# A change to a kernel

A Trainium2 kernel in raw Bass. Each change is traced through the code before it is run; then its result is given, and at the end why.

## The inputs

From the reference program:

~~~python
D_MODEL = 1024
BATCH = 1
SEQ = 256
DEPTH = 2
HEAD_DIM = 64
ATTN_SCALE = HEAD_DIM ** -0.5
SWA_HEADS = D_MODEL // 128
SWA_KV_HEADS = SWA_HEADS // 4
SWA_GROUP = SWA_HEADS // SWA_KV_HEADS
SWA_WINDOW = 128
SWA_BLOCK = 128
SC_WIDTH = D_MODEL // 2
SC_KSIZE = 3
MOBA_HEADS = D_MODEL // 128
MOBA_BLOCK = 256
MOBA_TOPK = 3
MOBA_QCHUNK = 32
N_ALIBI_HEADS = SWA_HEADS + MOBA_HEADS
FFN_HIDDEN = -(-8 * D_MODEL // (3 * 256)) * 256
ALPHA = (2 * DEPTH) ** 0.25
BETA = (8 * DEPTH) ** -0.25
LN_EPS = 1e-5
A_Q = SWA_HEADS * HEAD_DIM
A_KV = SWA_KV_HEADS * HEAD_DIM
C_QKV = MOBA_HEADS * HEAD_DIM
PROJ_SIZES = (A_Q, A_KV, A_KV,
              SC_WIDTH, SC_WIDTH, SC_WIDTH,
              C_QKV, C_QKV, C_QKV,
              D_MODEL, D_MODEL, D_MODEL)
PROJ_SPLITS = tuple(int(s) for s in np.cumsum(PROJ_SIZES)[:-1])
PROJ_WIDTH = int(sum(PROJ_SIZES))
CTX_LEN = 256
GRID_W = 64
EPS = 1e-6
HALF = 0.5
D_FF = 2816
N_ADA = 9
CONV_CH = 384
CONV_K = 31
N_HEADS = 8
def setup_inputs(seed=0):
    out = dict(first_inputs(seed))
    for name, value in second_inputs(seed + 1).items():
        if name != "x":
            out[name + "_2"] = value
    return out
def setup_inputs(seed=0):
    import zlib
    import numpy as np
    out = dict(_drawn_inputs(seed))
    spreads = {}
    factors = {'attn_sinks': 8.0,
     'ctx_2': 4.66,
     'g_ffn1_2': 8.0,
     'g_mix_2': 8.0,
     'b_dw_2': 32.433,
     'ln_g_conv_2': 46.503,
     'ln_b_conv_2': 51.507,
     'b_pw_conv_2': 32.049,
     'g_qnorm_2': 8.0,
     'w_uq_2': 2.749,
     'g_kvnorm_2': 8.0,
     'b_fourier_2': 31.445,
     'b_bgate_2': 24.105,
     'g_ffn2_2': 8.0,
     'g_final_2': 7.764}
    for name, (base, spread) in spreads.items():
        noise = np.random.default_rng([zlib.crc32(name.encode()), seed]).standard_normal(out[name].shape)
        drawn = base * np.exp(spread * noise) if base else spread * noise
        out[name] = jnp.asarray(drawn.astype(out[name].dtype))
    for name, factor in factors.items():
        out[name] = (out[name] * factor).astype(out[name].dtype)
    return out
~~~

## The kernel

This version passes the check below. Parts that the changes do not touch are left out, as marked.

~~~python
from contextlib import ExitStack
import numpy as np
import concourse.bass as bass
from concourse import mybir
ALU = mybir.AluOpType
ACT = mybir.ActivationFunctionType
F32 = mybir.dt.float32
F32R = mybir.dt.float32r
AX_X = mybir.AxisListType.X
P = 128
L = 2
D = 1024
DT = D // P
S = 256
QT = S // P
HD = 64
H = 8
FF = 2816
FT = FF // P
CHUNKS = [8, 8, FT - 16]
CHUNKS2 = [8, FT - 16, 8]
EARLY = 12
ALPHA = (2 * L) ** 0.25
BESIDE_UNITS = 36
GROUP = 4
GROUP_AT = [0, 7, 14, 21]
CONV_AT = {12: 0, 13: 1, 19: 2, 20: 3, 26: 4, 28: 5}
CONV_HIGH_AT = 27
# ... lines 29 to 34 stand in the diff
AHEAD = 3
SLOT = 8 * P
NADA = 9
CT = 3
TAPS = 31
PAD = TAPS // 2
ROPE = 32
QK = HD + ROPE
QLT, KVT = 3, 2
FG = 4
SLOPES = [2.0 ** (-8.0 * (i + 1.0) / (2 * H)) for i in range(2 * H)]
ADA_TILES = L * NADA * DT
BESIDE = {"up00": 1, "up01": 2, "up02": 2, "up10": 1, "up11": 1, "up12": 1, "fup100": 1, "fdown100": 1, "fup101": 4,
          "fdown101": 3, "fup102": 4, "fup200": 3, "fdown200": 4, "fup201": 4, "fup202": 4, "fup110": 4, "fdown110": 4,
          "fup111": 4, "fup112": 3}
CTX, LATENT, BOTH = (0, S), (S, 2 * S), (0, 2 * S)
MIX = [[(j, CTX) for j in range(EARLY)] + [(j, LATENT) for j in range(EARLY)] + [(j, BOTH) for j in range(EARLY, 16)],
       [(j, LATENT) for j in (0, 1, 3, 4, 5, 6, 7, 8)] + [(0, CTX), (1, CTX), (2, BOTH)] +
       [(j, LATENT) for j in range(9, 16)]]
LATENTS_IN = [EARLY + 5, 10]
class Follow:
    def __init__(self, sum_, root, inverse, spread, tiles):
        self.sum, self.root, self.inverse, self.spread, self.tiles = sum_, root, inverse, spread, tiles
DOWN = Follow(1, 2, 1, 2, {2: [0], 3: [1, 2], 4: [3], 5: [4, 5], 6: [6], 7: [7]})
UP = Follow(3, 3, 4, 5, {5: [0], 6: [1], 7: [2], 8: [3], 9: [4], 10: [5], 11: [6, 7]})
INTO = Follow(3, 3, 3, 5, {5: [0], 6: [1], 7: [2], 8: [3], 9: [4], 10: [5], 11: [6, 7]})
INTO_LAST = Follow(2, 2, 2, 4, {4: [0, 1], 5: [2, 3], 6: [4, 5], 7: [6, 7]})
def stages():
# ... lines 63 to 74 left out
    for l in range(L):
# ... lines 76 to 79 left out
        out.append((f"bm{l}", [8, 4, 8, 4, 8, CT] * DT))
# ... lines 81 to 83 left out
def passes():
    order = []
    for name, units in stages():
# ... lines 87 to 93 left out
        elif name[:3] == "mix":
            order.append((name, [every[j] for j, _ in MIX[int(name[3])]]))
# ... lines 96 to 103 left out
class Plan:
    def __init__(self):
        self.start, self.count, self.kt, self.offset = {}, {}, [], []
        size, place, at = {}, {}, 0
# ... lines 108 to 117 left out
        self.ada, at, loads = {}, 0, [0] * 4
# ... lines 119 to 127 left out
    def ada_iterations(self, tiles):
        return sum(e < tiles for e in self.ada_end) + 1
    def freed(self, u):
        return u // SLOTS
class Tally:
    def __init__(self, eng, sem):
        self.eng, self.sem, self.n, self.per, self.it = eng, sem, 0, 0, 0
    def add(self, ins, k=1):
        ins.then_inc(self.sem, k)
        self.n += k
        return ins
    def wait(self, k=0):
        self.n += k
        self.eng.wait_ge(self.sem, self.n + self.per * self.it)
    def enter(self, it, per):
        self.it, self.per, self.at = it, per, self.n
    def leave(self, iters):
        assert self.n - self.at == self.per, (self.sem, self.n - self.at, self.per)
        self.n += self.per * (iters - 1)
        self.it = self.per = 0
def repeat(eng, iters, body, tallies):
# ... lines 149 to 153 left out
    with eng.Fori(0, iters) as i:
# ... lines 155 to 157 left out
        for t, _ in tallies:
            t.leave(iters)
def columns(parts):
    out, at = {}, 0
# ... lines 162 to 167 left out
PAR2, NPAR2 = columns([("g_ffn1", L * DT), ("g_mix", L * DT), ("g_ffn2", L * DT), ("w_dw", L * TAPS * CT),
                       ("b_dw", L * CT), ("ln_g", L * CT), ("ln_b", L * CT), ("b_pw", L * DT),
# ... lines 170 to 175 left out
def program(nc, xT, ctxT, w_stream, w_ada, c_d, par1_d, par2_d, cst0_d, cst1_d, cst2_d, dft_d, out):
    plan = Plan()
    U = plan.start
    T2 = 2 * S
    with ExitStack() as ctx:
        def sem(name):
            return ctx.enter_context(nc.semaphore(name))
# ... lines 183 to 207 left out
        vpad = sb(two, "vpad", [P, CT, 2, S + 2 * PAD])
        acc = sb(two, "acc", [P, CT, T2])
# ... lines 210 to 245 left out
        ychi = over("ychi", VCONV, [P, CT, T2], F32R)
        csquares = over("csquares", VCONV, [P, CT, T2], F32)
# ... lines 248 to 255 left out
        banks = [ctx.enter_context(nc.psum_tensor(f"bank{b}", [P, 512], F32)) for b in range(SLOTS)]
        aux = ctx.enter_context(nc.psum_tensor("aux", [P, 4, 512], F32))
        banks += [aux[:, b, :] for b in range(4)]
        def p1(name, l, n):
            at, _ = PAR1[name]
            return par1[:, at + l * n:at + (l + 1) * n]
        def p2(name, l, n):
            at, _ = PAR2[name]
            return par2[:, at + l * n:at + (l + 1) * n]
# ... lines 265 to 287 left out
        s_out = sem("out_landed")
        s_dve = sem("dve_step")
        s_val = sem("dve_value_ready")
        s_dop = sem("dve_operand_ready")
        s_split = sem("act_split_ready")
        s_sread = sem("scores_read")
        s_prob = sem("probs_ready")
        s_outv = sem("out_ready")
        s_aval = sem("act_value_ready")
        s_mid = sem("first_block_out")
        s_ahi = sem("act_high_ready")
        s_sq = sem("squares_ready")
        s_nsq = sem("norm_squares_ready")
        s_hsq = sem("half_squares_ready")
        s_add = sem("half_squares_added")
        s_hsum = sem("half_squares_summed")
        s_aop = sem("act_operand_ready")
        s_pt = sem("turned_probs_ready")
        s_applied = sem("half_applied")
        s_hhigh = sem("half_high_ready")
        s_hlow = sem("half_low_ready")
        s_stat = sem("sum_ready")
        s_mean = sem("token_value_ready")
        s_score = sem("scores_ready")
        s_turned = sem("probs_turned")
# ... lines 313 to 318 stand in the diff
        s_cdev = sem("conv_deviation_ready")
        s_cmean = sem("conv_mean_ready")
        s_cvar = sem("conv_variance_ready")
        s_chigh = sem("conv_high_ready")
        s_clow = sem("conv_low_ready")
        score_bank = [banks[4], banks[5], banks[2]]
        ring1 = [bbb[:, 4 * r:4 * r + 4, :] for r in range(2)]
        ring2 = [big2[:, 4:6, :], big2[:, 6:8, :], vt[:, 0:2, :], vt[:, 2:4, :]]
        waste1, waste2 = bbb[:, 8:12, :], acc[:, 0:2, :]
        ring = lambda name: ring2 if name[0] == "f" else ring1
        block = ctx.enter_context(nc.Block())
        def after(u):
            return s_free[u % SLOTS], plan.freed(u) + 1
        def after_at(u0, j, i, per):
            u = u0 + j
            return s_free[u % SLOTS], plan.freed(u) + 1 + per // SLOTS * i
        @block.sync
        def _(sp):
            def load(u, it=0, per=0):
                if u >= SLOTS:
                    sp.wait_ge(s_low, u - SLOTS + 1 + per * it)
                n = plan.kt[u] * P
                if per:
                    src = w_stream[bass.ds((plan.offset[u + per] - plan.offset[u]) * it + plan.offset[u], P * n)]
                else:
# ... lines 344 to 357 left out
            load(1)
            sp.dma_start(x1[:, :, :], xT.rearrange("p (t s) -> p t s", t=DT)).then_inc(s_x, 16)
            for u in range(2, SLOTS):
                load(u)
            for name, n in plan.count.items():
                per = 12 if name.startswith("bm") else SLOTS
                first = SLOTS if U[name] == 0 else 0
                if name == "qkv0":
                    run(U[name] + first, 6, per)
                    first += 6
                    sp.dma_start(par1[:, :], par1_d).then_inc(s_const, 16)
                    sp.dma_start(cst0[:, :], cst0_d).then_inc(s_const, 16)
                    sp.dma_start(cst1[:, :], cst1_d).then_inc(s_const, 16)
                    sp.dma_start(cst2[:, :], cst2_d).then_inc(s_const, 16)
                    sp.dma_start(par2[:, :], par2_d).then_inc(s_const, 16)
                    sp.dma_start(h[:, :, 0:S], ctxT.rearrange("p (t s) -> p t s", t=DT)).then_inc(s_const, 16)
                run(U[name] + first, n - first, per)
                if name.startswith("mix"):
                    sp.wait_ge(s_used, U[name] + 1)
                    sp.dma_start(dft[:, 0:NDFT], dft_d).then_inc(s_dft, 16)
            for m in range(DT):
                sp.wait_ge(s_outv, m + 1)
                sp.dma_start(out[:, m * S:(m + 1) * S], big1[:, m, S:T2]).then_inc(s_out, 16)
            sp.wait_ge(s_out, 16 * DT)
        @block.gpsimd
# ... lines 383 to 389 stand in the diff
                    if m > 1:
                        added.wait()
                    squared.wait(1)
                    if m:
                        ins = nc.gpsimd.tensor_tensor(big1[:, 0, cols], big1[:, 0, cols], big1[:, m, cols], ALU.add)
                        if m < DT - 1:
                            added.add(ins)
                        else:
                            ins.then_inc(s_hsum, 1)
            pool.wait_ge(s_used, SLOTS)
            pool.dma_start(cs[:, :, :], c_d.rearrange("p (s d) -> p s d", s=2)).then_inc(s_c, 16)
            for name, (first, per, _, _) in plan.ada.items():
                if name in free:
                    stage, j = free[name]
                    pool.wait_ge(*after(U[stage] + j))
                if name == "fup100":
                    pool.wait_ge(s_mid, DT)
                def load(r, i):
                    n = P * D
                    at = (first + r) * n
                    src = w_ada[at:at + n] if i is None else w_ada[bass.ds(per * n * i + at, n)]
                    to = ring(name)[r]
                    pool.dma_start(to, src.rearrange("(p a b) -> p a b", p=P,
                                                     a=to.shape[1])).then_inc(s_ada_land[r], 16)
                if first:
                    pool.wait_ge(s_ada_sum, 2 * first)
                for r in range(per):
                    load(r, None)
                if plan.count[name] > SLOTS:
                    with pool.Fori(1, plan.count[name] // SLOTS) as i:
                        for r in range(per):
                            pool.wait_ge(s_ada_sum, 2 * per * i + 2 * (first + r + 1 - per))
# ... lines 422 to 427 stand in the diff
            sc = nc.scalar
            def high(u, it=0, per=0):
                if u >= plan.units:
                    return
                act.wait_ge(s_land[u % SLOTS], 16 * (u // SLOTS + 1) + 16 * (per // SLOTS) * it)
                if u >= SLOTS:
                    act.wait_ge(s_used, u - SLOTS + 1 + per * it)
                n = plan.kt[u] * P
                sc.copy(whi[:, u % SLOTS, 0:n], raw[:, u % SLOTS, 0:n]).then_inc(s_high, 1)
            def stream(u0, n, per, evac, tallies=(), then=None):
                iters = n // per
                if then is not None:
                    for j in range(n):
                        evac(j % per, j // per)
                        high(u0 + j + AHEAD)
                        then(j)
                    return
                def body(i):
                    for j in range(per):
                        evac(j, i)
                        high(u0 + j + AHEAD, i, per)
                repeat(act, iters - 1, body, tallies)
                for j in range(per):
                    evac(j, iters - 1)
                    high(u0 + n - per + j + AHEAD)
# ... lines 453 to 485 left out
            def attend1(i):
                for g, k in in_group(i, 10):
                    turned1(k)
                for first, half in ((13, 0), (15, 1)):
                    for g, _ in in_group(i, first, 1):
# ... lines 491 to 525 left out
            def half_square(s, m, u0=None):
# ... lines 527 to 530 left out
                ins.then_inc(s_nsq if u0 is None else s_hsq, 1)
# ... lines 532 to 562 left out
            def beside_shift(c):
                return lambda j: half_shift(0, 0, 0, APPLY_AT[c].index(j) + 4 * (c - 1)) if j in APPLY_AT[c] else None
# ... lines 565 to 650 left out
            def follow(l, which, s, f, before, silu=False):
                def then(j):
# ... lines 653 to 660 left out
                    for m in f.tiles.get(j, ()):
# ... lines 662 to 672 left out
            def ffn2(l, f, which, before):
                up, down = f"fup{f}{l}", f"fdown{f}{l}"
                if l == 0 and f == "1":
                    hidden2("fup100c", 0, S, to_second)
                    stream(U["fdown100c"], 8, 4, lambda j, i: None,
                           then=lambda j: [half_shift(0, 0, 1, m) for m in DOWN.tiles.get(j, ())])
# ... lines 679 to 689 left out
            def attention2(l, s):
# ... lines 691 to 699 left out
                for n in range(N + 1):
# ... lines 701 to 709 left out
                    if s and n == LN_AT[l] + 1:
                        for m in range(CT):
                            act.wait_ge(s_centred, CT * l + m + 1)
                            sc.activation(csquares[:, m, c0:T2], acc[:, m, c0:T2], ACT.Square).then_inc(s_csq, 1)
                    if s and n == LN_AT[l] + 4:
                        act.wait_ge(s_cvar, l + 1)
                        sc.activation(cdev[:, c0:T2], banks[3][:, c0:T2], ACT.Sqrt, bias=rms_eps,
                                      scale=1.0 / (CT * P)).then_inc(s_cdev, 1)
                        sc.preload_act_table(ACT.Exp)
                    if s and n == LN_AT[l] + 8:
                        lng, lnb = p2("ln_g", l, CT), p2("ln_b", l, CT)
                        for m in range(CT):
                            act.wait_ge(s_scaled, CT * l + m + 1)
                            sc.activation(ychi[:, m, c0:T2], acc[:, m, c0:T2], ACT.Silu, bias=lnb[:, m:m + 1],
                                          scale=lng[:, m:m + 1])
                            sc.activation(acc[:, m, c0:T2], acc[:, m, c0:T2], ACT.Silu, bias=lnb[:, m:m + 1],
                                          scale=lng[:, m:m + 1]).then_inc(s_chigh, 1)
            for l in range(L):
                last = l == L - 1
                c0 = S if last else 0
                ffn2(l, "1", 0, "fdown202" if l else "")
                if last:
# ... lines 732 to 737 left out
                for at, (j, (ca, cb)) in enumerate(MIX[l]):
# ... lines 739 to 746 left out
                    elif 9 <= j < 12:
                        sc.activation(acc[:, j - 9, ca:cb], src, ACT.Sigmoid).then_inc(read(u0, at), 1)
# ... lines 749 to 810 left out
                bg = p2("b_bgate", l, 3 * DT)
# ... lines 812 to 822 left out
                if last:
# ... lines 824 to 833 left out
        def _(dve):
            ve = nc.vector
            step = Tally(dve, s_dve)
            aval, ahi, mean, score, nsq, hhigh = (Tally(dve, s) for s in (s_aval, s_ahi, s_mean, s_score, s_nsq, s_hhigh))
# ... lines 838 to 868 left out
            def chained(ins):
                step.add(ins)
                step.wait()
# ... lines 872 to 879 left out
            def ada(name, j, i):
                first, per, loads, before = plan.ada[name]
                for o in range(2 * per):
                    if o * 4 // (2 * per) != j:
                        continue
# ... lines 885 to 892 left out
                    ve.tensor_tensor_reduce(out_, ring(name)[r],
                                            cs[:, s, :].rearrange("p (a b) -> p a b", a=out_.shape[1]), 1.0, 0.0,
                                            ALU.mult, ALU.add, sums[:, o:o + 1]).then_inc(s_ada_sum, 1)
# ... lines 896 to 902 left out
            def logits1(l, g, k):
# ... lines 904 to 910 left out
                chained(ve.scalar_tensor_tensor(logits[:, cols], dist[kind], -slope * HD ** 0.5,
                                                banks[4 + hh % 2][:, 0:TRI], ALU.mult, ALU.add))
                ve.tensor_reduce(peak[:, GROUP * g + k, :], logits[:, cols].rearrange("p (b c) -> p b c", b=3), AX_X,
                                 ALU.max).then_inc(s_sread, 1)
            def biases1(l, g):
# ... lines 916 to 920 left out
                if kind == "a":
                    sinks = p1("sinks", l, H * QT)[:, r]
                    step.add(ve.tensor_scalar(small[:, 3, r], sinks, HD ** 0.5, None, ALU.mult))
                step.add(ve.tensor_scalar(top[:, :, 0], pk[:, :, 0], 1.0, None, ALU.mult))
                chained(ve.tensor_tensor(top[:, :, 1], pk[:, :, 1], pk[:, :, 2], ALU.max))
                if kind == "a":
                    chained(ve.tensor_tensor(small[:, 0, r], small[:, 0, r], small[:, 3, r], ALU.max))
                    chained(ve.tensor_scalar(small[:, 1, r], small[:, 0, r], -HD ** -0.5, None, ALU.mult))
                    ve.tensor_tensor(small[:, 4, r], sinks, small[:, 1, r], ALU.add).then_inc(s_val, 1)
                else:
                    ve.tensor_scalar(smallc[:, 1, r], smallc[:, 0, r], -HD ** -0.5, None, ALU.mult).then_inc(s_val, 1)
            def scale1(g, k):
# ... lines 933 to 941 left out
                for qt, cols in enumerate((slice(at, at + P), slice(at + P, at + TRI))):
                    ins = ve.tensor_scalar(logits[:, cols], logits[:, cols], sm[:, 2, n + qt:n + qt + 1], None, ALU.mult)
# ... lines 944 to 950 left out
            def attend1(l, i):
# ... lines 952 to 955 left out
                for g, _ in in_group(i, 4, 1):
                    biases1(l, g)
                for first, half in ((13, 0), (15, 1)):
                    for g, _ in in_group(i, first, 1):
# ... lines 960 to 962 left out
            def short_conv(l, part):
                if part == 0:
                    dve.wait_ge(*after(U[f"bbb{l}"] + 11))
                    step.add(ve.tensor_tensor(bbb[:, 0:4, :], bbb[:, 0:4, :], bbb[:, 8:12, :], ALU.mult))
                elif part < 4:
                    w = p1("conv_w", l, 12)
                    step.wait()
                    k, d = 3 - part, part - 1
                    for j in range(4):
                        wk = w[:, 4 * k + j:4 * k + j + 1]
                        if d == 0:
                            ins = ve.tensor_scalar(bbb[:, 8 + j, :], bbb[:, j, :], wk, None, ALU.mult)
                        else:
                            ins = ve.scalar_tensor_tensor(bbb[:, 8 + j, d:S], bbb[:, j, 0:S - d], wk,
                                                          bbb[:, 8 + j, d:S], ALU.mult, ALU.add)
                        step.add(ins)
                elif part == 4:
                    step.wait()
                    ve.tensor_tensor(bbb[:, 8:12, :], bbb[:, 8:12, :], bbb[:, 4:8, :], ALU.mult).then_inc(s_val, 1)
# ... lines 982 to 984 left out
            def hidden(name, c0, c1, sg, hid, hi, lo, then=None, tile=0):
                u0 = U[name]
                def evac(j, i):
                    k = j // 2
                    if j % 2:
                        dve.wait_ge(*after_at(u0, j - 1, i, 4))
                        done(u0, j, i, 4)
                        ve.tensor_tensor(hid(k)[:, c0:c1], sg(k)[:, c0:c1], bank(u0, j)[:, c0:c1],
                                         ALU.mult).then_inc(read(u0, j), 1)
# ... lines 994 to 999 left out
            def diagonal(dst, value, n):
                ve.tensor_tensor(dst.rearrange("p (t c) -> p t c", t=n), ident.unsqueeze(1).to_broadcast([P, n, P]),
                                 value.unsqueeze(2).to_broadcast([P, n, P]), ALU.mult).then_inc(s_dop, 1)
            def centre1():
                mean.wait(1)
                for m in range(0, DT, 2):
                    ve.scalar_tensor_tensor(x1[:, m:m + 2, :], banks[6][:, 0:S].unsqueeze(1).to_broadcast([P, 2, S]),
                                            -1.0 / D, x1[:, m:m + 2, :], ALU.mult, ALU.add).then_inc(s_val, 1)
# ... lines 1008 to 1019 left out
            def scaled1():
                mean.wait(1)
                for m in range(0, DT, 2):
                    ve.tensor_tensor(lg[:, m:m + 2, :], x1[:, m:m + 2, :],
                                     banks[7][:, 0:S].unsqueeze(1).to_broadcast([P, 2, S]), ALU.mult).then_inc(s_val, 1)
# ... lines 1025 to 1033 left out
            def half_add(s, m):
                cols = slice(s * S, (s + 1) * S)
                if m > 1:
                    step.wait()
                nsq.wait(1)
                if m:
                    ins = ve.tensor_tensor(big1[:, 0, cols], big1[:, 0, cols], big1[:, m, cols], ALU.add)
                    if m < DT - 1:
                        step.add(ins)
# ... lines 1043 to 1049 left out
            def half_weight(l, which):
                w = 3 * which
                dve.wait_ge(s_ada_mod, plan.ada_iterations(DT * (NADA * l + w + 2)))
                gn = p2(("g_ffn1", "g_mix", "g_ffn2")[which], l, DT)
                chained(ve.scalar_tensor_tensor(scl[:, which, :, :], mods(l, w + 1), 1.0,
                                                gn.unsqueeze(2).to_broadcast([P, DT, 2]), ALU.add, ALU.mult))
            def half_apply(which, s, m, rms):
                cols = slice(s * S, (s + 1) * S)
                ve.scalar_tensor_tensor(big1[:, m, cols], h[:, m, cols], scl[:, which, m, s:s + 1], rms[:, cols],
                                        ALU.mult, ALU.mult).then_inc(s_applied, 1)
# ... lines 1060 to 1079 left out
            def half_tiles(l, which, s, f, rms):
                made = []
                def then(j):
                    tiles = f.tiles.get(j, ())
                    if 0 in tiles:
                        mean.wait(1)
                    for m in tiles:
# ... lines 1087 to 1089 left out
                    made.extend(tiles)
                    if DT - 1 in tiles:
# ... lines 1092 to 1094 left out
            def follow(l, which, s, f):
                tiles = half_tiles(l, which, s, f, banks[4 + QT * s])
                def then(j):
                    if j == f.inverse:
                        half_inverse(s)
                    tiles(j)
                return then
            def residual1(u0, first, last=True, then=None):
                def evac(j, i):
                    done(u0, j, i, 4)
                    m = 4 * i + j
                    if first:
                        ins = ve.scalar_tensor_tensor(x1[:, m, :], x1[:, m, :], ALPHA, bank(u0, j)[:, 0:S],
                                                      ALU.mult, ALU.add)
# ... lines 1109 to 1111 left out
                    if last and m:
                        dve.wait_ge(*after(u0 + m))
                        if m > 1:
                            step.wait()
                        ins = ve.tensor_tensor(xsum, x1[:, 0, :] if m == 1 else xsum, x1[:, m, :], ALU.add)
                        if m < DT - 1:
                            step.add(ins)
# ... lines 1119 to 1124 left out
            def beside_apply(c):
                def steps(j):
# ... lines 1127 to 1129 left out
                    if j in APPLY_AT[c]:
                        half_apply(0, 0, APPLY_AT[c].index(j) + 4 * (c - 1), banks[4])
                    if j - 1 in APPLY_AT[c]:
                        half_low(0, 0, 0, APPLY_AT[c].index(j - 1) + 4 * (c - 1))
                return steps
            for l in range(L):
# ... lines 1136 to 1145 left out
                def evac_m(j, i):
# ... lines 1147 to 1150 left out
                    ve.tensor_tensor(lg[:, br, :], gates[br][:, m, :], bank(u0, j)[:, 0:S],
                                     ALU.mult).then_inc(read(u0, j), 1)
# ... lines 1153 to 1159 left out
                stream(u0, 24, 12, evac_m, [(ahi, 4), (step, 4)])
# ... lines 1161 to 1173 left out
            def norm2(l, which, c0):
# ... lines 1175 to 1183 left out
                if which is None:
                    for m in range(DT):
                        ve.scalar_tensor_tensor(big1[:, m, c0:T2], h[:, m, c0:T2], p2("g_final", 0, DT)[:, m:m + 1],
                                                rms, ALU.mult, ALU.mult).then_inc(s_outv, 1)
                    return
                halves = [(s, slice(s * S, (s + 1) * S)) for s in range(c0 // S, 2)]
                for m in range(DT + 2):
                    if m < DT:
                        for s, cols in halves:
                            ins = ve.scalar_tensor_tensor(big1[:, m, cols], h[:, m, cols], scl[:, which, m, s:s + 1],
                                                          banks[4][:, cols], ALU.mult, ALU.mult)
# ... lines 1195 to 1202 left out
            def add_square(m, c0):
                if m:
                    dve.wait_ge(s_dve, step.n)
                nsq.wait(1)
                if m:
                    ins = ve.tensor_tensor(big1[:, 0, c0:T2], big1[:, 0, c0:T2], big1[:, m, c0:T2], ALU.add)
                    if m < DT - 1:
                        step.add(ins)
                    else:
                        ins.then_inc(s_dop, 1)
            def update(name, c0, end, gate, c1=None, then=None):
                u0 = U[name]
                def evac(j, i):
                    done(u0, j, i, 4)
                    m = 4 * i + j
                    for s in range(c0 // S, end // S):
                        cols = slice(s * S, (s + 1) * S)
                        ins = ve.scalar_tensor_tensor(h[:, m, cols], bank(u0, j)[:, cols], gate(m, s), h[:, m, cols],
                                                      ALU.mult, ALU.add)
# ... lines 1222 to 1233 left out
            def half_gate(l, f):
                part = {"1": 2, "2": 8}[f]
                dve.wait_ge(s_ada_mod, plan.ada_iterations(DT * (NADA * l + part + 1)))
                chained(ve.tensor_scalar(hgt[:, int(f) - 1, :, :], mods(l, part), 0.5, None, ALU.mult))
# ... lines 1238 to 1246 left out
            def ffn2(l, f, which, split):
                up, down = f"fup{f}{l}", f"fdown{f}{l}"
                if l == 0 and f == "1":
                    hidden2("fup100c", 0, S, to_second)
                    half_gate(l, f)
                    tiles = half_tiles(0, 0, 1, DOWN, banks[4])
                    def then(j):
                        if j == 0:
                            to_second(2 * CHUNKS2[0])
                        tiles(j)
                    update("fdown100c", 0, S, gate_of(f), then=then)
                    hidden2("fup100", S, T2)
                    update("fdown100", S, T2, gate_of(f))
                elif split:
                    hidden2(up + "0c", 0, S, follow(l, which, 1, UP))
                    hidden2(up + "0l", S, T2)
                    hidden2(up + "0", 0, T2, tile=EARLY // 2)
                    half_gate(l, f)
                    update(down + "0", 0, T2, gate_of(f))
                else:
                    hidden2(up + "0", S, T2)
                    half_gate(l, f)
                    update(down + "0", S, T2, gate_of(f))
                hidden2(up + "1", 0 if split else S, T2)
                update(down + "1", 0 if split else S, T2, gate_of(f))
                hidden2(up + "2", 0 if split else S, T2)
# ... lines 1273 to 1282 stand in the diff
                        dve.wait_ge(s_dve, self.last[m])
                        if k == 0:
                            ins = ve.tensor_scalar(a, v, wk, b[:, m:m + 1], ALU.mult, ALU.add)
                        else:
                            ins = ve.scalar_tensor_tensor(a, v, wk, a, ALU.mult, ALU.add)
                        if k < TAPS - 1:
                            step.add(ins)
                            self.last[m] = step.n
                        else:
                            ins.then_inc(s_conv, 1)
                        self.at += 1
            def attention2(l, s, conv):
                c0 = S if l == L - 1 else 0
                nk = (s + 1) * S
                N = H * QT
                def bias(n):
                    score.wait(1)
                    chained(ve.tensor_reduce(small[:, 0, n:n + 1], score_bank[n % 3][:, 0:nk], AX_X, ALU.max))
                    ve.tensor_scalar(small[:, 1, n:n + 1], small[:, 0, n:n + 1], -QK ** -0.5, None,
                                     ALU.mult).then_inc(s_val, 1)
                def scale(n):
                    aval.wait(1)
                    chained(ve.reciprocal(small[:, 3, n:n + 1], small[:, 2, n:n + 1]))
                    ve.tensor_scalar(pp[:, n % 2, 0:nk], pp[:, n % 2, 0:nk], small[:, 3, n:n + 1], None,
                                     ALU.mult).then_inc(s_prob, 1)
                bias(0)
                bias(1)
                bias(2)
                scale(0)
                for n in range(N + 1):
                    if n + 1 < N:
                        scale(n + 1)
                    if n + 3 < N:
                        bias(n + 3)
                    if n and n % 4 == 0:
                        ahi.wait(1)
                        j = n // 4 - 1
                        rest(ylo[:, j, s * S:(s + 1) * S], banks[j % 2][:, 0:S], yhi[:, j, s * S:(s + 1) * S])
                    if not s:
# ... lines 1322 to 1328 stand in the diff
                            ve.scalar_tensor_tensor(acc[:, m, c0:T2], banks[3][:, c0:T2], -1.0 / (CT * P),
                                                    acc[:, m, c0:T2], ALU.mult, ALU.add).then_inc(s_centred, 1)
                    if n == LN_AT[l] + 5:
                        dve.wait_ge(s_cdev, l + 1)
                        chained(ve.reciprocal(cdev[:, c0:T2], cdev[:, c0:T2]))
                    if n == LN_AT[l] + 6:
                        for m in range(CT):
                            ve.tensor_tensor(acc[:, m, c0:T2], acc[:, m, c0:T2], cdev[:, c0:T2],
                                             ALU.mult).then_inc(s_scaled, 1)
                    if n == LN_AT[l] + 8:
                        dve.wait_ge(s_scaled, CT * (l + 1))
                        for m in range(CT):
                            dve.wait_ge(s_chigh, CT * l + m + 1)
                            ve.tensor_tensor(yclo[m][:, c0:T2], acc[:, m, c0:T2], ychi[:, m, c0:T2].bitcast(F32),
                                             ALU.subtract).then_inc(s_clow, 1)
            for l in range(L):
                last = l == L - 1
                c0 = S if last else 0
                ffn2(l, "1", 0, True)
                if last:
                    seam("fdown112", "fdown112c", 1, gate_of("1"), l, 1)
                    then = follow(l, 1, 0, INTO_LAST)
                else:
                    seam("fdown102c", "fdown102", 0, gate_of("1"), l, 1)
                    then = follow(l, 1, 1, INTO)
                u0 = U[f"mix{l}"]
                conv = Convolution(l, c0)
                dve.wait_ge(s_used, u0 + 1)
                step.add(ve.memset(vpad[:, :, :, :], 0.0))
                s0 = c0 // S
                for at, (j, (ca, cb)) in enumerate(MIX[l]):
                    low(u0 + at + AHEAD)
# ... lines 1361 to 1371 stand in the diff
                        dve.wait_ge(*after(u0 + [EARLY + 2, 10][l]))
                        step.add(ve.tensor_tensor(vt[HD:QK, 3, S:T2], vt[HD:QK, 3, S:T2], cos, ALU.mult))
                        chained(ve.tensor_tensor(big1[HD:QK, 2, 0:S], big1[HD:QK, 2, 0:S], sin, ALU.mult))
                        ve.tensor_tensor(vt[HD:QK, 3, S:T2], vt[HD:QK, 3, S:T2], big1[HD:QK, 2, 0:S],
                                         ALU.add).then_inc(s_val, 1)
                    if at == 3:
                        aval.wait(1)
                        chained(ve.reciprocal(rs2, rs2))
                        for m in range(KVT):
                            ve.scalar_tensor_tensor(big1[:, m, :], big1[:, m, :], p2("g_kvnorm", l, KVT)[:, m:m + 1],
                                                    rs2, ALU.mult, ALU.mult).then_inc(s_val, 1)
                    if at == 4:
                        aval.wait(1)
                        chained(ve.reciprocal(rs3[:, c0:T2], rs3[:, c0:T2]))
                        for m in range(QLT):
                            ve.scalar_tensor_tensor(vt[:, m, c0:T2], vt[:, m, c0:T2],
                                                    p2("g_qnorm", l, QLT)[:, m:m + 1], rs3[:, c0:T2],
                                                    ALU.mult, ALU.mult).then_inc(s_val, 1)
                    if at == 5:
                        for m in range(KVT):
                            ahi.wait(1)
                            rest(ylo[:, m, :], big1[:, m, :], yhi[:, m, :])
                    if at == 6:
                        for m in range(QLT):
                            ahi.wait(1)
# ... lines 1397 to 1406 stand in the diff
                u0 = U[f"kv{l}"]
                for j in range(8):
                    low(u0 + j + AHEAD)
                    conv.taps(2)
                u0 = U[f"q{l}"]
                bcast = lambda t: t.unsqueeze(1).to_broadcast([ROPE, 2, S])
                for j in range(H):
                    low(u0 + j + AHEAD)
                    if j % 2:
                        dve.wait_ge(*after(u0 + j))
                        qx = big1[HD:QK, j - 1:j + 1, S:T2]
                        sw = swapped[j // 2].rearrange("p (a t) -> p a t", a=2)
                        step.add(ve.tensor_tensor(qx, qx, bcast(cos), ALU.mult))
                        chained(ve.tensor_tensor(sw, sw, bcast(sin), ALU.mult))
                        ve.tensor_tensor(qx, qx, sw, ALU.add).then_inc(s_dop, 1)
                for s in range(c0 // S, 2):
                    attention2(l, s, conv)
                u3 = U[f"bm{l}"]
                by = {0: p2("b_pw", l, DT), 2: p2("b_four", l, DT)}
                def evac_m2(j, i):
                    if j % 2 == 0:
                        return
                    br, m = (j % 6 // 2 + 1) % 3, 2 * i + j // 6
                    dve.wait_ge(*after_at(u3, j - 1, i, 12))
                    done(u3, j, i, 12)
                    bias = by[br][:, bass.ds(m, 1)] if br in by else 0.0
                    t = 3 * (j // 6)
                    ve.scalar_tensor_tensor(big2[:, t + br, c0:T2], bank(u3, j)[:, c0:T2], bias, pp[:, br, c0:T2],
                                            ALU.add, ALU.mult).then_inc(read(u3, j), 1)
# ... lines 1436 to 1440 left out
                stream(u3, 6 * DT, 12, evac_m2, [(step, 2)])
# ... lines 1442 to 1444 left out
                if last:
# ... lines 1446 to 1455 left out
        def _(pe):
            te = nc.tensor
            split, sq, dop, aop, prob, pt, hlow, hsum = (
                Tally(pe, s) for s in (s_split, s_sq, s_dop, s_aop, s_prob, s_pt, s_hlow, s_hsum))
# ... lines 1460 to 1551 left out
            def scores1(l, g, k):
                kind, _ = kind_of(g)
# ... lines 1554 to 1568 left out
            def outputs1(g, k):
                kind, _ = kind_of(g)
# ... lines 1571 to 1680 left out
            def attention2(l, s):
# ... lines 1682 to 1690 left out
                              start=True, stop=True).then_inc(s_score, 1)
                def turn_(n):
                    prob.wait(1)
                    for k in range(nk // P):
                        ins = te.transpose(banks[6 + n % 2][:, k * P:(k + 1) * P], pp[:, n % 2, k * P:(k + 1) * P], ident)
                    ins.then_inc(s_turned, 1)
                def outputs(n):
                    pt.wait(1)
                    hh, qt = n // QT, n % QT
                    if n % 4 == 0 and n >= 8:
                        split.wait(1)
                    r = slice(HD * (hh % 2), HD * (hh % 2) + HD)
                    for k in range(nk // P):
                        ins = te.matmul(banks[hh // 2 % 2][r, qt * P:(qt + 1) * P], vt[:, k, hh * HD:(hh + 1) * HD],
                                        pp[:, 2 + n % 2, k * P:(k + 1) * P], start=k == 0, stop=k == nk // P - 1)
                    if n % 4 == 3:
                        ins.then_inc(s_head, 1)
                for n in range(3):
                    scores(n)
                for n in range(N + 1):
                    if n < N:
                        turn_(n)
                    if n:
                        outputs(n - 1)
                    if n + 3 < N:
# ... lines 1716 to 1722 stand in the diff
                        for m in range(CT):
                            pe.wait_ge(s_csq, CT * l + m + 1)
                            ins = te.matmul(banks[3][:, c0:T2], ones, csquares[:, m, c0:T2],
                                            start=m == 0, stop=m == CT - 1)
                        ins.then_inc(s_cvar, 1)
                split.wait(2)
            def norm2(c0):
                by_token(big1[:, 0, :], c0 // P, T2 // P)
                spread(banks[4][:, c0:T2], rs2[:, c0:T2])
            for l in range(L):
                last = l == L - 1
                c0 = S if last else 0
                ffn2(l, "1", True)
                if last:
                    seam("fdown112", "fdown112c", 1, y2h, y2l, 1)
                    then = follow(0, INTO_LAST)
                else:
                    seam("fdown102c", "fdown102", 0, y2h, y2l, 1)
                    then = follow(1, INTO)
                u0, at = U[f"mix{l}"], 0
                fresh = (0, EARLY) if l == 0 else (0, 8)
                while at < len(MIX[l]):
                    j, (ca, cb) = MIX[l][at]
                    n = 2 if at in fresh else 1
                    if n == 2:
# ... lines 1748 to 1750 left out
                    for _ in range(n):
# ... lines 1752 to 1798 left out
                def rows(part):
                    def at(j, k):
                        if j % 6 == 5:
                            if part == 0 and k == 0:
                                pe.wait_ge(s_clow, CT * (l + 1))
# ... lines 1804 to 1808 left out
                if last:
# ... lines 1810 to 1818 left out
def tiles(w, cols=P):
# ... lines 1820 to 1824 left out
def weight_stream(a):
    out = []
    for l in range(L):
        w = a["w_in"][l]
        q = w[:, 0:512].reshape(D, 2, 4, HD).transpose(0, 2, 1, 3).reshape(D, 512)
        out += [tiles(q), tiles(w[:, 512:768]), tiles(w[:, 2304:3840]), tiles(w[:, 768:2304]), tiles(w[:, 3840:])]
        br = [tiles(a[f"w_branch_{x}"][l]) for x in "abc"]
        out += [b[m] for m in range(DT) for b in br]
        out.append(tiles(a["w_out"][l]))
        out += swiglu_units(a["w_ffn_gate"][l], a["w_ffn_up"][l], a["w_ffn_down"][l], CHUNKS)
    for l in range(L):
        for f in "12":
            if f == "2":
                w = a["w_in_2"][l]
                kr = w[:, 1408:1440]
                out += [tiles(w[:, 1152:1408]), tiles(np.concatenate([kr, kr, kr, kr[:, SWAP]], 1)),
                        tiles(w[:, 768:1152]), tiles(w[:, 0:768]), tiles(w[:, 1440:1952])]
                kv = a["w_ukv_2"][l].reshape(-1, H, 2, HD)
                out += [tiles(kv[:, :, 0].reshape(-1, H * HD)), tiles(kv[:, :, 1].reshape(-1, H * HD))]
                q = a["w_uq_2"][l].reshape(-1, H, QK)
                out.append(tiles(np.concatenate([q, q[:, :, HD + SWAP]], 2).reshape(-1, H * P)))
                g = tiles(a["w_bgate_2"][l])
                br = [tiles(a[x][l]) for x in ("w_pw_conv_2", "w_o_mla_2", "w_fourier_2")]
                out += [y for m in range(DT) for b in (1, 2, 0) for y in (g[b * DT + m], br[b][m])]
                out.append(tiles(a["w_out_2"][l]))
# ... lines 1850 to 1852 left out
def swiglu_units(gate, up, down, chunks):
    own = np.stack([tiles(gate), tiles(up)], 1).reshape(2 * FT, -1)
    out, t = [], 0
    for n in chunks:
        out += [own[2 * t:2 * (t + n)], tiles(down[t * P:(t + n) * P])]
# ... lines 1858 to 1860 left out
    c0 = np.zeros((P, NCST0), np.float32)
# ... lines 1862 to 1884 left out
def layouts(a):
# ... lines 1886 to 1891 left out
    par2 = np.concatenate([by_feature(a[n + "_2"]) for n in
                           ("g_ffn1", "g_mix", "g_ffn2", "w_dw", "b_dw", "ln_g_conv", "ln_b_conv", "b_pw_conv",
                            "g_qnorm", "g_kvnorm", "b_fourier", "b_bgate", "g_final", "b_ada")], 1)
    c0, c1, c2, dft = constants()
# ... lines 1896 to 1912 left out
~~~

## The check

Each version is built for the chip and then run in the instruction-level simulator with its race detector on. The run must end, and the outputs must be finite and agree with the reference within bounds. A version can fail by a data race, a semaphore race, a deadlock, NaN or inf, wrong values, a read of memory that it has not written, or a refusal by the build. The simulator fills memory that was never written with NaN and refuses most reads of bytes that still belong to an earlier tile.

## Change 1, to the kernel above

~~~diff
--- before.py
+++ after.py
@@ -29,6 +29,7 @@
 APPLY_AT = {1: [1, 3, 5, 7], 2: [1, 4, 7, 10]}
 TRI = 3 * P
 LN_AT = [6, 8]
+CONV_POOL = (1, 2)
 LN_EPS = 1e-5
 EPS = 1e-6
 SLOTS = 4
@@ -313,6 +314,9 @@
         s_head = sem("heads_ready")
         s_gate = sem("gates_ready")
         s_conv = sem("convolved")
+        s_pconv = sem("pool_convolved")
+        s_tap = sem("pool_tap_done")
+        s_vpad = sem("pool_conv_input_ready")
         s_centred = sem("conv_centred")
         s_scaled = sem("conv_scaled")
         s_csq = sem("conv_squares_ready")
@@ -383,7 +387,29 @@
         def _(pool):
             free = {"up00": ("merge0", 23), "up10": ("merge1", 23), "fup200": ("bout0c", 0)}
             seams = {"fup102": (0, 1), "fup200": (0, 1), "fup202": (0, 1), "fup112": (1, 0)}
-            added, squared = Tally(pool, s_add), Tally(pool, s_hsq)
+            convolutions = {"fup102": 0, "fup112": 1}
+            added, squared, tapped = Tally(pool, s_add), Tally(pool, s_hsq), Tally(pool, s_tap)
+            def convolve(l):
+                c0 = S if l == L - 1 else 0
+                w, b = p2("w_dw", l, TAPS * CT), p2("b_dw", l, CT)
+                last = {}
+                for m in CONV_POOL:
+                    pool.wait_ge(s_vpad, len(CONV_POOL) * l + CONV_POOL.index(m) + 1)
+                for k in range(TAPS):
+                    for m in CONV_POOL:
+                        a = acc[:, m, c0:T2].rearrange("p (s t) -> p s t", t=S)
+                        v = vpad[:, m, c0 // S:2, k:k + S]
+                        wk = w[:, k * CT + m:k * CT + m + 1]
+                        if k == 0:
+                            ins = nc.gpsimd.tensor_scalar(a, v, wk, b[:, m:m + 1], ALU.mult, ALU.add)
+                        else:
+                            pool.wait_ge(s_tap, last[m])
+                            ins = nc.gpsimd.scalar_tensor_tensor(a, v, wk, a, ALU.mult, ALU.add)
+                        if k < TAPS - 1:
+                            tapped.add(ins)
+                            last[m] = tapped.n
+                        else:
+                            ins.then_inc(s_pconv, 1)
             def add_squares(s):
                 cols = slice(s * S, (s + 1) * S)
                 for m in range(DT):
@@ -422,6 +448,8 @@
                             load(r, i)
                 for s in seams.get(name, ()):
                     add_squares(s)
+                if name in convolutions:
+                    convolve(convolutions[name])
         @block.scalar
         def _(act):
             val, stat, turned, head, applied = (Tally(act, s) for s in (s_val, s_stat, s_turned, s_head, s_applied))
@@ -1273,10 +1301,12 @@
             class Convolution:
                 def __init__(self, l, c0):
                     self.l, self.c0, self.at, self.last = l, c0, 0, [0] * CT
+                    self.tiles = [m for m in range(CT) if m not in CONV_POOL]
+                    self.n = TAPS * len(self.tiles)
                 def taps(self, n):
                     w, b = p2("w_dw", self.l, TAPS * CT), p2("b_dw", self.l, CT)
-                    for _ in range(min(n, TAPS * CT - self.at)):
-                        k, m = self.at // CT, self.at % CT
+                    for _ in range(min(n, self.n - self.at)):
+                        k, m = self.at // len(self.tiles), self.tiles[self.at % len(self.tiles)]
                         a = acc[:, m, self.c0:T2].rearrange("p (s t) -> p s t", t=S)
                         v = vpad[:, m, self.c0 // S:2, k:k + S]
                         wk = w[:, k * CT + m:k * CT + m + 1]
@@ -1322,7 +1352,7 @@
                         conv.taps(1)
                         continue
                     if n < LN_AT[l]:
-                        conv.taps(-(-(TAPS * CT - conv.at) // (LN_AT[l] - n)))
+                        conv.taps(-(-(conv.n - conv.at) // (LN_AT[l] - n)))
                     if n == LN_AT[l] + 1:
                         dve.wait_ge(s_cmean, l + 1)
                         for m in range(CT):
@@ -1361,11 +1391,15 @@
                     if 9 <= j < 12 and cb == T2:
                         m = j - 9
                         dve.wait_ge(*after(u0 + at))
-                        step.add(ve.tensor_tensor(
+                        ins = ve.tensor_tensor(
                             vpad[:, m, s0:2, PAD:PAD + S],
                             big2[:, 4 + m, c0:T2].rearrange("p (s t) -> p s t", t=S),
-                            acc[:, m, c0:T2].rearrange("p (s t) -> p s t", t=S), ALU.mult))
-                        conv.last[m] = step.n
+                            acc[:, m, c0:T2].rearrange("p (s t) -> p s t", t=S), ALU.mult)
+                        if m in CONV_POOL:
+                            ins.then_inc(s_vpad, 1)
+                        else:
+                            step.add(ins)
+                            conv.last[m] = step.n
                     then(at)
                     at -= LATENTS_IN[l]
                     if at == 1:
@@ -1397,10 +1431,10 @@
                             t = (2, 3, 8)[m]
                             rest(ylo[:, t, c0:T2], vt[:, m, c0:T2], yhi[:, t, c0:T2])
                     if j >= 12:
-                        conv.taps(4 if last else 6)
+                        conv.taps(2)
                 for n in range(FG * (2 - c0 // S)):
                     g, s = n % FG, n // FG + c0 // S
-                    conv.taps(6 if last else 3)
+                    conv.taps(2 if last else 1)
                     ahi.wait(1)
                     rest(ylo[:, 4 + g, s * S:(s + 1) * S], banks[6 + n % 2][:, 0:S],
                          yhi[:, 4 + g, s * S:(s + 1) * S])
@@ -1716,7 +1750,10 @@
                         scores(n + 3)
                     if s and n == LN_AT[l]:
                         for m in range(CT):
-                            pe.wait_ge(s_conv, CT * l + m + 1)
+                            on_pool = m in CONV_POOL
+                            n_ = len(CONV_POOL) if on_pool else CT - len(CONV_POOL)
+                            at = CONV_POOL.index(m) if on_pool else [t for t in range(CT) if t not in CONV_POOL].index(m)
+                            pe.wait_ge(s_pconv if on_pool else s_conv, n_ * l + at + 1)
                             ins = te.matmul(banks[3][:, c0:T2], ones, acc[:, m, c0:T2], start=m == 0, stop=m == CT - 1)
                         ins.then_inc(s_cmean, 1)
                     if s and n == LN_AT[l] + 3:
~~~

### Trace

1. Hunks in order.
 - `CONV_POOL = (1, 2)` is a new constant.
 - Three semaphores are added: `s_pconv`, `s_tap`, `s_vpad`.
 - The Pool block gains a tally `tapped` and `convolve(l)`, which reads `vpad` and `par2` and writes `acc[:, 1:3]`.
 - `convolve` is called after the seams of `fup102` and `fup112`.
 - `Convolution` on the Vector engine keeps only tile 0, with `n = 31`.
 - The tap pacing before `LN_AT` uses `conv.n`.
 - The gating product increments `s_vpad` for m = 1, 2 and `s_dve` for m = 0.
 - The tap counts per mix unit and per Fourier step shrink.
 - PE waits on `s_conv` or `s_pconv` per tile before the mean matmul.

2. Counts of `s_vpad`. The product is traced under `if 9 <= j < 12 and cb == T2`. In layer 0, the context entries have cb = 256 and are skipped; the latent entries j = 9, 10, 11 sit at 21, 22, 23. In layer 1 they sit at 11, 12, 13. So `s_vpad` gains exactly two per layer, m = 1 first. Pool waits for `2*l + index + 1`: 1 and 2 in layer 0, 3 and 4 in layer 1. Both waits stand before any tap. The counts match.

3. Does `s_vpad` also cover the padding columns? `step.add(ve.memset(vpad...))` increments only `s_dve`, and Pool never waits on that. Pool reads `vpad[:, m, ., 0:S]` at k = 0, which includes the zeros. On the Vector queue, a `chained` operation runs `step.wait()` with a count that includes the memset. In layer 0, `LATENTS_IN` is 17, so shifted steps 1 and 3 fall at 18 and 20, before 21. In layer 1 it is 10, so the shifted step 1 falls at 11, after the m = 0 product and before m = 1 at 12. Each Pool-bound product is therefore issued after the memset's completion was observed, and the `s_vpad` increment on the product carries that order to Pool.

4. Inputs of the product and its target. The Vector engine waits `after(u0 + at)` before it reads `acc` (sigmoid by ScalarE) and `big2`. The product finishes its read of `acc[:, m]` before incrementing `s_vpad`, so the k = 0 overwrite of `acc[:, m]` by Pool is ordered after it. `par2` lands under `s_const`, on which Pool has no printed wait. The Vector engine has already used `par2` columns (`half_weight`, `g_kvnorm`) before these products; its own wait is in lines left out, and the order reaches Pool through `s_vpad`.

5. The tap chain on Pool. First trips: k = 0, m = 1 gives `tapped.n` = 1; m = 2 gives 2. At k = 1, m = 1 waits for `s_tap >= 1`, issues, n = 3; m = 2 waits for 2, n = 4. At k = 15, m = 1 waits for 29 and leaves 31. At k = 29 the counts end at 59 and 60. At k = 30 they wait for 59 and 60 and increment `s_pconv`. Layer 1 starts at n = 60: its first two taps need no tap wait, then waits are 61, 62.
 Could the tap of m = 2 meet a wait meant for m = 1? The Trainium skill, GPSIMD Engine Reference, says an instruction completes when all eight cores are done. Each core takes instructions in order, so the later tap cannot complete ahead of the earlier one. The same page's warning about consecutive Pool instructions concerns an unawaited dependency; the dependent tap here does wait, and each core handles its own partitions.

6. Legality. `vpad`, `acc`, `par2` are SBUF tensors in fp32, so the skill's rule that GpSimd cannot touch PSUM is kept. Shapes: layer 0 gives `a` = [128, 2, 256] and `v` = [128, 2, 256]; layer 1 gives [128, 1, 256] for both. The slice `k:k + S` ends at 286 for k = 30, equal to 256 + 30. Scalars are [128, 1]. Is `scalar_tensor_tensor` accepted on Pool? The Trainium skill does not say; this stays a residual doubt.

7. Does Pool hold up anything while it waits? After `fup102`, both `add_squares` halves precede `convolve(0)`. The second half's squares feed the norm whose tiles are followed during the mix; Pool serves it before blocking. Next in Pool's order come the `fup200` loads, gated on `bout0c`, which is later than the convolution. For `fup112` the halves run as (1, 0), then `convolve(1)`; nothing in the seams follows it. No cycle appears: the products need units on PE and ScalarE, not a Pool result beyond the squares already added.

8. PE waits. m = 0: on `s_conv`, n_ = 1, value l + 1; the Vector engine increments it once per layer. m = 1: `s_pconv >= 2l + 1`; m = 2: `2l + 2`. Increments are 2 per layer from Pool. All match, and the matmul reads `acc` after completion.

9. Vector taps. Tile list [0], k = `at`, 31 in all. Layer 0: four units with j >= 12 give 8, eight Fourier steps give 8, the kv stage offers 16 and takes 15. Layer 1: 8 + 8 (four steps of 2) + 15. `min(n, self.n - self.at)` then yields 0, and the pacing expression gives 0 too. Each tap waits for `self.last[0]`, set by the product and then by each tap.

10. Later reuse. `acc` is centred after `s_cmean`, which follows both `s_pconv` waits. `csquares` over `VCONV` is written by ScalarE after `s_centred`, so Pool's reads of `vpad` are finished by then whatever the region holds at that address. The layer 1 memset, the layer 1 sigmoid and `waste2 = acc[:, 0:2, :]` in the later `ada` steps all come after this chain. The `big2` slots refilled by Pool's own DMA for `fup200` come after Pool's `s_vpad` waits.

11. Products m = 1, 2 no longer count in `s_dve`. Does a reader need that count? The printed users of `conv.last[m]` are the taps, which now touch only m = 0; other waits use `step.n`, which simply omits them. Their outputs go to Pool alone.

12. Weighing. Arithmetic per tile keeps its order and its fp32 operands. The riskiest new access is Pool's read of the zeroed `vpad` borders without a direct wait on the memset; the Vector engine's `chained` waits before the `s_vpad` products close it. A residual risk lies in the Pool form of `scalar_tensor_tensor` and in unseen overlays of `vpad`. The version is expected to pass.

Verdict before the run: it passes the check (chance of passing: 82 in 100).

### Result

The version was refused by the build.

~~~text
ValueError: I-2972: Engine Pool is invalid for TensorScalarPtr instruction. Must be DVE. A scalar_tensor_tensor runs only on the Vector engine (DVE), and the compiler refuses the program. Use nc.vector.scalar_tensor_tensor
  line 1946, in kernel: program(nc, *args)
  line 386, in program: @block.gpsimd
  line 452, in _: convolve(convolutions[name])
  line 407, in convolve: ins = nc.gpsimd.scalar_tensor_tensor(a, v, wk, a, ALU.mult, ALU.add)
~~~

## Trying a fix

The message refuses `nc.gpsimd.scalar_tensor_tensor` in `convolve`, at line 407, called from line 452: this operation belongs to the Vector engine alone. Change 1 moved the Vector tap to Pool unchanged. Step 6 only doubted that form. At k = 0 both `tensor_scalar` calls, m = 1 and 2, were built; k = 1 was refused. All 60 later taps use that one line; no other printed Pool line does. Each needs a `tensor_scalar` product and a `tensor_tensor` add, with a scratch tile and a wait between them. `vpad[:, 0]` has the right shape and is dead once the Vector engine's last tap increments `s_conv`, so no SBUF is added. Both tiles share the scratch, so a product must also wait for the preceding add, which at k = 30 counts on `s_pconv`.

~~~diff
--- before.py
+++ after.py
@@ -393,5 +393,6 @@
                 c0 = S if l == L - 1 else 0
                 w, b = p2("w_dw", l, TAPS * CT), p2("b_dw", l, CT)
-                last = {}
+                product = vpad[:, 0, c0 // S:2, 0:S]
+                pool.wait_ge(s_conv, l + 1)
                 for m in CONV_POOL:
                     pool.wait_ge(s_vpad, len(CONV_POOL) * l + CONV_POOL.index(m) + 1)
@@ -404,9 +405,12 @@
                             ins = nc.gpsimd.tensor_scalar(a, v, wk, b[:, m:m + 1], ALU.mult, ALU.add)
                         else:
-                            pool.wait_ge(s_tap, last[m])
-                            ins = nc.gpsimd.scalar_tensor_tensor(a, v, wk, a, ALU.mult, ALU.add)
+                            tapped.wait()
+                            if k == TAPS - 1 and m != CONV_POOL[0]:
+                                pool.wait_ge(s_pconv, len(CONV_POOL) * l + CONV_POOL.index(m))
+                            tapped.add(nc.gpsimd.tensor_scalar(product, v, wk, None, ALU.mult))
+                            tapped.wait()
+                            ins = nc.gpsimd.tensor_tensor(a, a, product, ALU.add)
                         if k < TAPS - 1:
                             tapped.add(ins)
-                            last[m] = tapped.n
                         else:
                             ins.then_inc(s_pconv, 1)
~~~

Only `tensor_scalar` and `tensor_tensor` remain on Pool, forms the build accepted before line 407. `s_conv` reaches l + 1 without help from the pending `convolve(l)` or anything behind it on Pool, so the new wait closes no visible cycle. `s_tap` gains 120 per layer; the k = 30 wait on `s_pconv` is 1, then 3. The product is rounded separately. Remaining risks are unseen overlays on `vpad` or `acc` and a semaphore limit, both judged small. Chance of passing: 83 in 100.

The patched version passed the check.

The run confirms that the split form builds on Pool and that the reuse of `vpad[:, 0]` is ordered; the patched version was not run on a chip. The 60 later taps counted in the try are those of one layer; the two layers have 120. It cures the fault for the check. It gives up the overlap of Pool's taps with the Vector engine's tile 0, and the shared scratch runs Pool's two tiles in turn. `pool.wait_ge(s_conv, l + 1)` could stand after the k = 0 taps, which do not use the scratch.

## Why change 1 failed

The deciding rule comes from the build's message: a `scalar_tensor_tensor` is an instruction of the Vector engine only, whatever its operands and waits. Before the change every tap was issued through `ve`, so the form met the one engine that takes it.

On a chip. The build refuses this version, so no program exists and nothing reaches a chip.

The trace in hindsight. Step 6 left open the question that decided the case, and step 12 forecast a pass with it still open. Before the run, the printed code offered a strong sign: the existing Pool arithmetic is `nc.gpsimd.tensor_tensor(..., ALU.add)`, while every printed `scalar_tensor_tensor` of the passing kernel is issued through `ve`. That is no proof, but it made an engine form new to this kernel the leading risk, above the `vpad` borders that step 12 ranked as riskiest.

Steps 2, 8 and 9 hold. Step 9's count, by which the Vector engine finishes tile 0 in the kv stage, also supports the patched version: the `s_conv` increment on which Pool now waits comes before the attention and needs nothing from `convolve`.

To carry over. When a change moves arithmetic to another engine, settle for each instruction form whether that engine accepts it. A `scalar_tensor_tensor` builds on the Vector engine only; on Pool the patched version uses `tensor_scalar` followed by `tensor_tensor`, which needs a scratch tile and a wait between the two.
